# A change to a kernel

A Trainium2 kernel in raw Bass. Each change is traced through the code before it is run; then its result is given, and at the end why.

## The inputs

From the reference program:

~~~python
D_MODEL = 1024
BATCH = 1
SEQ = 512
DEPTH = 1
NSA_HEADS = 8
NSA_KV_GROUPS = 2
NSA_HEAD_DIM = 64
CMP_LEN = 32
CMP_STRIDE = 16
CMP_HIDDEN = 256
SEL_BLOCK = 64
SEL_TOPK = 16
WINDOW = 512
MLA_HEADS = 8
MLA_NOPE = 64
MLA_ROPE = 32
MLA_V = 64
MLA_Q_RANK = 384
MLA_KV_RANK = 256
ROPE_THETA = 10000.0
D_FF = 4 * D_MODEL
Q_BLOCK = 128
EPS = 1e-6
FORCE_BONUS = 1000.0
NSA_HG = NSA_HEADS // NSA_KV_GROUPS
NSA_Q_DIM = NSA_HEADS * NSA_HEAD_DIM
NSA_KV_DIM = NSA_KV_GROUPS * NSA_HEAD_DIM
IN_SPLITS = (NSA_Q_DIM, NSA_KV_DIM, NSA_KV_DIM, NSA_KV_DIM, NSA_KV_DIM, NSA_KV_DIM, NSA_KV_DIM,
             3 * NSA_HEADS, MLA_Q_RANK, MLA_KV_RANK, MLA_ROPE, D_MODEL, D_MODEL)
IN_DIM = sum(IN_SPLITS)
CHUNK = 64
D_MIX = D_MODEL
D_SSM = D_MIX // 2
D_ATT = D_MIX - D_SSM
SSM_GROUP = 16
N_SSM_GROUPS = D_SSM // SSM_GROUP
SSM_STATE = 64
HEAD_DIM = 64
N_HEADS = D_ATT // HEAD_DIM
LEFT_CHUNKS = 8
BAND = (LEFT_CHUNKS + 1) * CHUNK
MAX_REL = 128
D_IN = D_SSM + 3 * D_ATT
def setup_inputs(seed=0):
    out = dict(first_inputs(seed))
    for name, value in second_inputs(seed + 1).items():
        if name != "x":
            out[name + "_2"] = value
    return out
def setup_inputs(seed=0):
    import zlib
    import numpy as np
    out = dict(_drawn_inputs(seed))
    spreads = {}
    factors = {'b_ada': 2.714,
     'g_mix': 4.721,
     'pe_ck': 8.0,
     'pe_cv': 4.979,
     'g_cq': 8.0,
     'g_ckv': 7.012,
     'ssm_lam_re_2': 200.0,
     'ssm_b_glu_2': 8.0,
     'g_mlp': 3.154,
     'ssm_lam_im_2': 36.632,
     'ssm_log_dt_2': 39.904,
     'ssm_b_re_2': 50.344,
     'ssm_b_im_2': 50.88,
     'ssm_c_re_2': 50.616,
     'ssm_c_im_2': 50.36}
    for name, (base, spread) in spreads.items():
        noise = np.random.default_rng([zlib.crc32(name.encode()), seed]).standard_normal(out[name].shape)
        drawn = base * np.exp(spread * noise) if base else spread * noise
        out[name] = __import__('jax').numpy.asarray(drawn.astype(out[name].dtype))
    for name, factor in factors.items():
        out[name] = (out[name] * factor).astype(out[name].dtype)
    return out
~~~

## The kernel

This version passes the check below. Parts that the changes do not touch are left out, as marked.

~~~python
import concourse.bass as bass
from concourse import mybir
from contextlib import ExitStack
import numpy as np
F32 = mybir.dt.float32
F32R = mybir.dt.float32r
I32 = mybir.dt.int32
ACT = mybir.ActivationFunctionType
ALU = mybir.AluOpType
AX = mybir.AxisListType
P = 128
T = 512
D = 1024
KD = D // P
TT = T // P
# ... lines 16 to 19 left out
HEADS, DH = 8, 64
MLA_SCALE = 96.0 ** -0.5
NCMP = 31
SSM_L = 8
SSM_C = T // SSM_L
# ... lines 25 to 43 left out
U_GLU = U_V2 + 4
# ... lines 45 to 56 left out
G_GLU = G_IN2 + 12
# ... lines 58 to 68 left out
def program(nc, a, out, scr, dbg=None):
    with ExitStack() as ctx:
        S = {}
        ATTS = {"nsa": 16, "mla": 8, "chk": 8}
        NORMS = {"n1": 8, "ncq": 3, "nckv": 2, "n2": 8, "n3": 8, "nssm": 4, "n4": 8}
        def since(name, value):
            who, _, what = name.partition("_")
            for group in (NORMS, ATTS):
                if who in group:
                    who_before = list(group)[:list(group).index(who)]
                    before = [group[k] for k in who_before]
                    split = sum(before) if group is NORMS else 0
                    if group is NORMS and what in ("h", "hi", "lo"):
                        return split + value
                    per = (lambda n: n if what in ("sq", "ac") else 1) if group is NORMS else \
                        (lambda n: {"o": n, "pta": 2 * n, "ptd": 2 * n}.get(what, 4 * n))
                    own = {"pta": 2 * ATTS["nsa"], "ptd": -2 * ATTS["nsa"]}.get(what, 0) if group is ATTS and who_before else 0
                    return sum(map(per, before)) + own + value
            return value
        def sem(name):
            who, _, what = name.partition("_")
            name = "norm_" + what if who in NORMS else "att_" + what if who in ATTS else name
            if name not in S:
                S[name] = ctx.enter_context(nc.semaphore(name))
            return S[name]
# ... lines 94 to 103 left out
        ident = keep("ident", [P, P])
        ones = keep("ones", [P, P])
# ... lines 106 to 108 left out
        stat = keep("stat", [P, 8, 4])
# ... lines 110 to 116 left out
        hb = keep("hb", [P, 2, T])
        xT = keep("xT", [P, KD, T])
        wraw = keep("wraw", [P, RING, D])
        whi = keep("whi", [P, RING, D], F32R)
        wlo = keep("wlo", [P, RING, D], F32R)
        H0 = base[0]
        hhi = keep("hhi", [P, KD, T], F32R)
        hlo = keep("hlo", [P, KD, T], F32R)
        X0 = base[0]
        K = 1024
        def x_at(name, kb, shape, dt=F32):
            return at(name, X0 + int(kb * K), shape, dt)
        diag = hb[:, 1, :]
        xs = at("xs", H0, [P, TT, D])
        qT = x_at("qT", 0, [P, 4, T])
        kdup = x_at("kdup", 8, [P, 2, 2, T])
        vnat = x_at("vnat", 16, [P, TT, 2, P])
        vblk = x_at("vblk", 20, [P, 2, 4, DH])
        kcT = x_at("kcT", 22, [P, 2, NCMP])
        gates = x_at("gates", 22.5, [P, TT, 24])
        qm = x_at("qm", 23, [P, HEADS, T])
        km = x_at("km", 39, [P, HEADS, T])
        vm = x_at("vm", 55, [P, TT, HEADS * DH])
        bias = x_at("bias", 63, [P, 4, T])
        cmask = x_at("cmask", 71, [P, T])
        onsa = x_at("onsa", 73, [P, TT, T])
        omla = x_at("omla", 81, [P, TT, T])
        ppb = x_at("ppb", 89, [P, 4, T])
        ptb = x_at("ptb", 97, [P, 4, T])
        sq = x_at("sq", 71, [P, 3, T])
# ... lines 147 to 154 stand in the diff
        cqlo = x_at("cqlo", 95, [P, 3, T], F32R)
        krot = x_at("krot", 101, [P, T])
        rope = x_at("rope", 103, [P, T])
        ckhi = x_at("ckhi", 63, [P, 2, T], F32R)
        cklo = x_at("cklo", 67, [P, 2, T], F32R)
# ... lines 160 to 183 left out
        xn = x_at("xn", 47, [P, TT, D])
        gfin = x_at("gfin", 93, [P, D])
        uT = x_at("uT", 0, [P, 4, SSM_L, SSM_C])
# ... lines 187 to 202 left out
        yatt = x_at("yatt", 88, [P, TT, T])
        yssm = x_at("yssm", 40, [P, 4, SSM_L, SSM_C])
        ygel = x_at("ygel", 8, [P, 4, T])
        ghi = x_at("ghi", 48, [P, 4, T], F32R)
        glo = x_at("glo", 56, [P, 4, T], F32R)
        ysg = x_at("ysg", 64, [P, 4, T])
# ... lines 209 to 231 left out
        ps = ctx.enter_context(nc.psum_tensor("ps", [P, 8, T], F32))
        def col(name, i=0):
            return vcol[:, VROWS[name][0] + i:VROWS[name][0] + i + 1]
# ... lines 235 to 238 left out
        def freed(eng, g, turn=0):
            eng.wait_ge(sem(f"t_free{g % 2}"), g // 2 + 1 + turn * (RING // 2))
# ... lines 241 to 273 left out
        def chunk_heads():
            return [dict(q=q2[64 * (h % 2):64 * (h % 2) + 64, h // 2, :], k=k2[64 * (h % 2):64 * (h % 2) + 64, h // 2, :],
                         v=lambda b, h=h: v2[:, b, 64 * h:64 * h + 64],
                         bias=bias2[:, h, :], scale=DH ** -0.5, o=yatt, h=h, gate=None, rescale=False)
                    for h in range(HEADS)]
        ATT = {"nsa": (nsa_heads(), ppb, ptb), "mla": (mla_heads(), ppb, ptb), "chk": (chunk_heads(), ppb2, ptb2)}
# ... lines 280 to 286 left out
        NORM = {"n1": (lambda k: xT[:, k, :], 8, sq), "ncq": (lambda k: zl[:, k, :], 3, sq),
                "nckv": (lambda k: zl[:, 3 + k, :], 2, sq), "n2": (lambda k: xT[:, k, :], 8, sq),
                "n3": (lambda k: xT[:, k, :], 8, sq3), "nssm": (lambda k: ysg[:, k, :], 4, sq2),
                "n4": (lambda k: xT[:, k, :], 8, sq)}
        AFTER = {"n1": (lambda k: gain[:, 0, k:k + 1], lambda k: mod(0, k), hhi, hlo),
                 "ncq": (lambda k: col("g_cq", k), None, cqhi, cqlo),
                 "nckv": (lambda k: col("g_ckv", k), None, ckhi, cklo),
                 "n2": (lambda k: gain[:, 1, k:k + 1], lambda k: mod(3, k), hhi, hlo),
                 "n3": (lambda k: gmix2[:, k:k + 1], None, hhi, hlo),
                 "nssm": (lambda k: col("norm_ssm_out_g_2", k), None, hhi, hlo),
                 "n4": (lambda k: col("norm_ffn_g_2", k), None, hhi, hlo)}
        block = ctx.enter_context(nc.Block())
        @block.sync
        def _(sp):
            def slot_free(u):
                if u >= RING:
                    sp.wait_ge(sem("w_lo"), u - RING + 1)
            def load(u, dst, src):
                sp.dma_start(dst, src).then_inc(sem(f"w_in{slot(u)}"), 16)
            def raw(u, lo=0, hi=D):
                return wraw[:, slot(u), lo:hi]
            sp.dma_start(xs[:], a["x"][0].rearrange("(t p) d -> p t d", p=P)).then_inc(sem("x_in"), 16)
            def load_a1(i):
# ... lines 310 to 322 stand in the diff
                    w = (i - 3) // 2
                    sp.wait_ge(sem("ada_used"), 8)
                    sp.wait_ge(sem("ada_pe"), 8)
                    for m in range(4):
                        sp.dma_start(cmpw[4 * w + m].rearrange("p (k n) -> p k n", k=4),
                                     a[("w_ck1", "w_cv1")[w]][0].rearrange("(k p) n -> p k n", p=P)[:, 4 * m:4 * m + 4, :]
                                     ).then_inc(sem(f"ada_in{2 + w}"), 16)
# ... lines 330 to 346 left out
            for n in range(KD):
# ... lines 348 to 356 left out
                if n == 0:
                    for m in range(64):
                        part, k, half = 2 + m // 16, m // 2 % 8, m % 2
                        if m >= 2:
                            sp.wait_ge(sem("ada2_used"), m - 1)
                        c = D * part + T * half
                        sp.dma_start(aring2[:, m % 2, :], a["w_ada"][0][P * k:P * k + P, c:c + T]
                                     ).then_inc(sem(f"ada_in{m % 2}"), 16)
            def columns(u0, n, src):
                with loop(sp, n // RING) as i:
                    for j in range(RING):
                        sp.wait_ge(sem("w_lo"), u0 + RING * i + j - RING + 1)
# ... lines 369 to 371 left out
            def rows(u0, n, src):
                with loop(sp, n // RING) as i:
                    for j in range(RING):
                        sp.wait_ge(sem("w_lo"), u0 + RING * i + j - RING + 1)
# ... lines 376 to 396 left out
            with loop(sp, NF2 // 2) as i:
                for j in range(4):
                    u = U_GU + j
                    sp.wait_ge(sem("w_lo"), U_GU + 4 * i + j - RING + 1)
# ... lines 401 to 403 left out
            for t in range(TT):
                sp.wait_ge(sem("o_ready"), t + 1)
                sp.dma_start(out[0, P * t:P * t + P, :], xn[:, t, :]).then_inc(sem("stored"), 16)
            sp.wait_ge(sem("stored"), 16 * TT)
# ... lines 408 to 414 left out
        def _(pool):
# ... lines 416 to 431 left out
            TTo, TS, CP = pool.tensor_tensor, pool.tensor_scalar, pool.tensor_copy
            def STT(out, in0, scalar, in1, op0, op1):
                part = pv[0:16, 22, :] if out.shape[-1] == P else dtl[0:16, 6, :]
                link(TS(part, in0, scalar, None, op0))
                return TTo(out=out, in0=part, in1=in1, op=op1)
# ... lines 437 to 444 left out
            pool.wait_ge(sem("km_rope"), HEADS)
# ... lines 446 to 449 left out
            pool.dma_start(scr["relp"], bass.AP(scr["rel"].tensor, 0, [[0, P], [640, HEADS], [1, 640]])).then_inc(sem("relp_out"), 16)
# ... lines 451 to 592 left out
            for m in range(4):
                freed(pool, G_IN2 + m)
                pool.dma_start(scr["u"][m], uT[:, m, :, :]).then_inc(sem("u_out"), 16)
# ... lines 596 to 609 left out
            for m in range(4):
                for g in range(8):
                    pool.dma_start(yssm[16 * g:16 * g + 16, m, :, :],
                                   bass.AP(scr["y"].tensor, (8 * m + g) * SSM_C, [[32 * SSM_C, 16], [16 * 32 * SSM_C, SSM_L], [1, SSM_C]])
                                   ).then_inc(sem("y_in"), 16)
# ... lines 615 to 618 left out
        def _(pe):
# ... lines 620 to 641 left out
            def norm_spread(nm):
                pe.wait_ge(sem(nm + "_dg"), since(nm + "_dg", 1))
                pe.matmul(ps[:, 7, :], ones[:, :], diag, start=True, stop=True).then_inc(sem(nm + "_r"), 1)
# ... lines 645 to 647 left out
            def attention(nm):
                heads, pb, tb = ATT[nm]
                N = 4 * len(heads)
                for s in range(N + 3):
# ... lines 652 to 666 left out
                    if 0 <= r < N:
# ... lines 668 to 671 left out
                        for kb in range(r % 4 + 1):
                            last = pe.transpose(ps[:, 4 + r % 2, P * kb:P * kb + P], pb[:, r % 4, P * kb:P * kb + P], ident[:, :])
# ... lines 674 to 687 left out
            for k in range(KD):
                if k >= 2:
                    pe.wait_ge(sem(("xt_ev", "xt_ev2")[k % 2]), k // 2)
                for t in range(TT):
                    last = pe.transpose(ps[:, 2 + k % 2, P * t:P * t + P], xs[:, t, P * k:P * k + P], ident[:, :])
                last.then_inc(sem("xt_t"), 1)
            pe.wait_ge(sem("vec_in"), 16 * 6)
            pe.wait_ge(sem("vec2_in"), 16 * (len(VROWS) - 6 + 2))
            pe.transpose(ps[:, 4, 0:NV], vrow[0:NV, 0, :], ident[0:NV, 0:NV])
            pe.transpose(ps[:, 4, NV:NV + 32], vrow[0:32, 1, :], ident[0:32, 0:32]).then_inc(sem("vec_t"), 1)
# ... lines 698 to 707 stand in the diff
                    norm_rows("n1")
                if k == 6:
# ... lines 710 to 716 stand in the diff
                pe.wait_ge(sem("parb_in"), 16 * 6)
                for i in range(7):
                    pe.transpose(ps[:, 2, 16 * i:16 * i + 16], pv[0:16, i, :], ident[0:16, 0:16])
                for c in range(2):
                    for m in range(4):
                        last = pe.transpose(ps[:, (3, 6)[c], P * m:P * m + P], craw[:, c, m, :, :].rearrange("p r n -> p (r n)"), ident[:, :])
                last.then_inc(sem("par_t"), 1)
            def ssm_chunk(qq):
# ... lines 725 to 727 left out
                for c in range(2):
                    for i in range(4):
                        last = pe.transpose(ps[:, 2 + c, P * i:P * i + P], w1t[:, c, i, :], ident[:, :])
# ... lines 731 to 733 left out
                        last = pe.matmul(ps[0:32, 4, P * i:P * i + P], bpair[:, c, 4 * qq + i, :, :].rearrange("p g h -> p (g h)"),
                                         cpw[:, c, i, 0:8, :].rearrange("p j h -> p (j h)"), start=(c == 0), stop=(c == 1))
                last.then_inc(sem("kk_t"), 1)
            def compress():
                for w in range(2):
# ... lines 739 to 745 stand in the diff
                                last = pe.matmul(ps[:, 2 + half, 0:62],
                                                 cmpw[4 * w + i][:, 256 * m + P * half:256 * m + P * half + P],
                                                 flat[:, w, 4 * i + m, :],
                                                 start=(i == 0 and m == 0), stop=(i == 3 and m == 3))
# ... lines 750 to 762 left out
            for i in range(len(A1_COLS)):
# ... lines 764 to 766 left out
                dense(u, g, hhi, hlo, ready="n1_lo" if i == 0 else None).then_inc(sem("tile"), 1)
                if i == 6:
                    for br in range(2):
                        freed(pe, G_A1 + 4 + br)
                        for t in range(TT):
                            last = pe.transpose(ps[:, 2 + br, P * t:P * t + P], zv[:, br, P * t:P * t + P], ident[:, :])
# ... lines 773 to 778 left out
            dense(u, g, hhi, hlo).then_inc(sem("tile"), 1)
# ... lines 780 to 846 left out
            for n in range(KD):
                for j in range(2):
# ... lines 849 to 851 left out
                    dense(u, g, hhi, hlo).then_inc(sem("tile"), 1)
# ... lines 853 to 918 left out
            pe.matmul(ps[:, 6, :], ones[:, :], hb[:, 0, :], start=True, stop=True).then_inc(sem("xf_r"), 1)
# ... lines 920 to 928 left out
            dense_loop(U_IN2 + 8, G_IN2 + 8, 4, hhi, hlo)
            pe.wait_ge(sem("s_ev"), 4)
            for i in range(4):
                u = U_V2 + i
                unit_ready(u)
                for t in range(TT):
                    for k in range(2):
                        last = mm3(ps[:, 2 + t, :], hhi[:, 2 * i + k, P * t:P * t + P], hlo[:, 2 * i + k, P * t:P * t + P],
# ... lines 937 to 951 left out
            freed(pe, G_GLU - 1)
            attention("chk")
            for i in range(4):
                u, g = U_GLU + i // 2, G_GLU + i
                unit_ready(u)
                bank_free(g)
# ... lines 958 to 971 stand in the diff
            norm_sum("n4")
            for t in range(TT):
                for half in range(2):
                    i = 2 * t + half
                    if i >= 4:
                        pe.wait_ge(sem("xn_ev"), i - 3)
                    for k in range(4):
                        last = pe.transpose(ps[:, 2 + i % 4, P * k:P * k + P], xT[:, 4 * half + k, P * t:P * t + P], ident[:, :])
                    last.then_inc(sem("xn_t"), 1)
            dense_loop(U_GU, G_GU, 2 * NF2, hhi, hlo, ("n4_lo", KD))
# ... lines 982 to 984 left out
        def _(act):
            A = act.activation
            def split_hi(u):
# ... lines 988 to 991 left out
                A(whi[:, slot(u), :], wraw[:, slot(u), :], ACT.Copy).then_inc(sem("w_hi"), 1)
            def split_hi_turn(u, i, name, value):
                act.wait_ge(sem(f"w_in{slot(u)}"), 16 * w_count(u) + 16 * i)
                act.wait_ge(sem(name), value)
                A(whi[:, slot(u), :], wraw[:, slot(u), :], ACT.Copy).then_inc(sem("w_hi"), 1)
            def ssm_out(qq):
# ... lines 998 to 1005 left out
                for c in range(2):
                    A(stg[:, c, :, :].rearrange("p q n -> p (q n)"), ps[:, 2 + c, :], ACT.Copy).then_inc(sem("stg_ev"), 1)
                act.wait_ge(sem("kk_t"), qq + 1)
                A(kst[0:32, :, :].rearrange("p g n -> p (g n)"), ps[0:32, 4, :], ACT.Copy).then_inc(sem("stg_ev"), 1)
# ... lines 1010 to 1013 left out
            def nxt(u):
                if u + AHEAD < U_END:
                    split_hi(u + AHEAD)
            def norm_square(nm, k):
# ... lines 1018 to 1020 left out
                A(buf[:, k % 3, :], src(k), ACT.Square).then_inc(sem(nm + "_sq"), 1)
            def norm_root(nm, width):
                act.wait_ge(sem(nm + "_st"), since(nm + "_st", 1))
                A(stat[:, 1, :], ps[:, 6, 0:4], ACT.Sqrt, scale=1.0 / width, bias=eps[:, 0:1]).then_inc(sem(nm + "_rt"), 1)
# ... lines 1025 to 1043 left out
            def attention(nm):
                heads, pb, tb = ATT[nm]
                N = 4 * len(heads)
                for s in range(N + 2):
                    if s < N:
# ... lines 1049 to 1055 left out
                        A(pb[:, s % 4, 0:w], ps[:, score_bank(s), 0:w], ACT.Exp, bias=smax[:, s % 4:s % 4 + 1], scale=-1.0,
                          accum_out=rsum[:, (s // 4) % 2, b:b + 1]).then_inc(sem(nm + "_p"), 1)
                    r = s - 2
                    if r >= 0 and turned(nm, r)[0] == nm + "_pta":
# ... lines 1060 to 1063 left out
                        A(tb[:, r % 4, 0:w], ps[:, 4 + r % 2, 0:w], ACT.Copy).then_inc(sem(nm + "_pta"), 1)
            act.dma_start(ident[:], a["identity"]).then_inc(sem("ident_in"), 16)
# ... lines 1066 to 1068 left out
            for k in range(0, KD, 2):
                act.wait_ge(sem("xt_t"), k + 1)
                A(xT[:, k, :], ps[:, 2, :], ACT.Copy).then_inc(sem("xt_ev"), 1)
            act.wait_ge(sem("ones_ok"), 2)
            norm_squares("n1", D, lambda k: act.wait_ge(sem(("xt_ev", "xt_ev2")[k % 2]), k // 2 + 1))
# ... lines 1074 to 1076 left out
            for i in range(len(A1_COLS)):
                u, g, c = U_A1 + i, G_A1 + i, A1_COLS[i]
                nxt(u)
                if c in (C_KC, C_VC):
                    w = i
                    act.wait_ge(sem("tile"), g + 1)
                    for gr in range(2):
                        A(x2[0:64, w, gr, :], ps[64 * gr:64 * gr + 64, bank(g), :], ACT.Copy).then_inc(sem("x2"), 1)
# ... lines 1085 to 1100 left out
                if i == 4:
# ... lines 1102 to 1108 left out
                    A(kcT[:].rearrange("p g n -> p (g n)"), ps[:, 4, 0:62], ACT.Copy).then_inc(sem("cmp_free"), 1)
# ... lines 1110 to 1139 left out
            A(cpt[:, 0:4, :].rearrange("p b n -> p (b n)"), ps[:, 4, :], ACT.Copy).then_inc(sem("cpt"), 1)
            act.wait_ge(sem("oc_t"), 1)
            A(onsa[:, 0, :], ps[:, 6, :], ACT.Copy)
            A(onsa[:, 1, :], ps[:, 7, :], ACT.Copy).then_inc(sem("oc_ev"), 1)
            attention("nsa")
            attention("mla")
            for i in range(8):
                act.wait_ge(sem("ot_t"), i + 1)
                A(othi[:, i, :], ps[:, 4 + i % 2, :], ACT.Copy).then_inc(sem("ot_hi"), 1)
            for n in range(KD):
# ... lines 1150 to 1158 left out
                A(yhi[:, n, :], ym[:, 2, :], ACT.Copy).then_inc(sem("y_hi"), 1)
# ... lines 1160 to 1186 left out
            def f_hi(nm, j, idx, counted):
                if counted:
                    act.wait_ge(sem(nm + "_used"), since(nm + "_used", idx - 1))
                A(fhi[:, j % 2, :], ff[:, idx, :] if isinstance(idx, int) else ff[:, bass.ds(idx, 1), :].rearrange("p a t -> p (a t)"),
                  ACT.Copy).then_inc(sem(nm + "_hi"), 1)
# ... lines 1192 to 1206 left out
            for k in range(KD):
                act.wait_ge(sem("fc2_evac"), k + 1)
                A(sq3[:, k, :], xT[:, k, :], ACT.Square).then_inc(sem("n3_sq"), 1)
            act.wait_ge(sem("n3_ms"), 1)
            A(stat[:, 1, :], stat[:, 6, :], ACT.Sqrt, scale=1.0 / D, bias=eps[:, 1:2]).then_inc(sem("n3_rt"), 1)
            A(stat[:, 3, :], ps[:, 0, 0:4], ACT.Sqrt, scale=1.0 / D, bias=eps[:, 0:1]).then_inc(sem("xf_rt"), 1)
            split_hi(U_IN2 + AHEAD - 1)
            norm_hi("n3")
            for i in range(12):
                u, g = U_IN2 + i, G_IN2 + i
                nxt(u)
                if i < 4:
                    act.wait_ge(sem("tile"), g + 1)
                    free(A(uT[:, i, :, :].rearrange("p j c -> p c j"), ps[:, bank(g), :].rearrange("p (c j) -> p c j", j=SSM_L),
                           ACT.Copy), g)
                else:
                    copy_out((q2, k2)[(i - 4) // 4][:, i % 4, :], ps[:, bank(g), :], g)
                if i == 8:
                    act.wait_ge(sem("s_done"), 1)
                    for c in range(2):
                        for half in range(2):
                            A((sA, sB)[c][:, 8 * half:8 * half + 8, :].rearrange("p q c -> p (q c)"), ps[:, 2 + 2 * c + half, :],
                              ACT.Copy).then_inc(sem("s_ev"), 1)
            for i in range(4):
                nxt(U_V2 + i)
            act.wait_ge(sem("v2_t"), 4)
            for t in range(TT):
                A(v2[:, t, :], ps[:, 2 + t, :], ACT.Copy).then_inc(sem("v2_ev"), 1)
            for m in range(4):
                act.wait_ge(sem("ssm_y"), 1)
                A(yg[:, 16 * (m % 2) + m // 2:16 * (m % 2) + 16:2, :], ps[:, 2 + m, :].rearrange("p (q c) -> p q c", q=8),
                  ACT.Copy).then_inc(sem("yg_ev"), 1)
            attention("chk")
            for m in range(4):
                act.wait_ge(sem("yk"), m + 1)
                A(ygel[:, m, :].rearrange("p (c j) -> p c j", j=SSM_L), yssm[:, m, :, :].rearrange("p j c -> p c j"),
                  ACT.Gelu_apprx_tanh).then_inc(sem("gel"), 1)
# ... lines 1244 to 1263 stand in the diff
            for i in range(8):
                act.wait_ge(sem("xn_t"), i + 1)
                A(xn[:, i // 2, 512 * (i % 2):512 * (i % 2) + 512], ps[:, 2 + i % 4, :], ACT.Copy).then_inc(sem("xn_ev"), 1)
            def silu(i, j):
                if j % 2 == 0:
                    g = G_GU + j
                    act.wait_ge(sem("tile"), G_GU + RING * i + j + 1)
                    freed(act, G_GU + j + 1 - RING, i)
                    free(A(rb[:, j // 2, :], ps[:, bank(g), :], ACT.Silu), g)
            hi_loop(U_GU, G_GU, 2 * NF2, silu)
            freed(act, G_GU + 2 * NF2 - 1)
            rows_hi(U_DN, NF2, "f2")
            for t in range(TT):
                act.wait_ge(sem("xo"), 2 * t + 2)
                A(ff[:, 2 * (t % 2):2 * (t % 2) + 2, :].rearrange("p a b -> p (a b)"), xn[:, t, :], ACT.Square,
                  accum_out=stat[:, 5, t:t + 1]).then_inc(sem("row_sq"), 1)
                act.wait_ge(sem("row_ms"), 1 + t + 1)
                A(stat[:, 6, t:t + 1], stat[:, 7, t:t + 1], ACT.Sqrt).then_inc(sem("row_rt"), 1)
        @block.vector
        def _(dve):
# ... lines 1284 to 1286 left out
                i.then_inc(sem("dve_chain"), 1)
                dve.wait_ge(sem("dve_chain"), chain[0])
            TTo, TS, STT, CP = dve.tensor_tensor, dve.tensor_scalar, dve.scalar_tensor_tensor, dve.tensor_copy
            def split_lo(u):
                dve.wait_ge(sem("w_hi"), u + 1)
                TTo(out=wlo[:, slot(u), :], in0=wraw[:, slot(u), :], in1=whi[:, slot(u), :].bitcast(F32),
                    op=ALU.subtract).then_inc(sem("w_lo"), 1)
            def nxt(u):
                if u + AHEAD < U_END:
                    split_lo(u + AHEAD)
            def norm_add(nm, k):
# ... lines 1298 to 1303 left out
                TTo(out=hb[:, 0, :], in0=buf[:, 0, :] if k == 1 else hb[:, 0, :], in1=buf[:, k % 3, :], op=ALU.add
# ... lines 1305 to 1308 left out
            def diagonal(rows):
                return TTo(out=diag.rearrange("p (t n) -> p t n", t=TT), in0=ident[:, :].unsqueeze(1).to_broadcast([P, TT, P]),
                           in1=rows.unsqueeze(2).to_broadcast([P, TT, P]), op=ALU.mult)
            def norm_inverse(nm):
                dve.wait_ge(sem(nm + "_rt"), since(nm + "_rt", 1))
                link(dve.reciprocal(stat[:, 0, :], stat[:, 1, :]))
                diagonal(stat[:, 0, :]).then_inc(sem(nm + "_dg"), 1)
            def norm_apply(nm):
# ... lines 1317 to 1319 left out
                for k in range(n + 1):
                    if k < n:
                        if k >= 2:
                            dve.wait_ge(sem(nm + "_lo"), since(nm + "_lo", k - 1))
                        STT(out=hb[:, k % 2, :], in0=src(k), scalar=mul(k), in1=ps[:, 7, :], op0=ALU.mult, op1=ALU.mult
                            ).then_inc(sem(nm + "_h"), 1)
                    if k >= 1:
                        dve.wait_ge(sem(nm + "_hi"), since(nm + "_hi", k))
                        if add is None:
                            e = TTo(out=lo[:, k - 1, :], in0=hb[:, (k - 1) % 2, :], in1=hi[:, k - 1, :].bitcast(F32), op=ALU.subtract)
                        else:
                            e = STT(out=lo[:, k - 1, :], in0=hb[:, (k - 1) % 2, :], scalar=add(k - 1), in1=hi[:, k - 1, :].bitcast(F32),
                                    op0=ALU.add, op1=ALU.subtract)
                        e.then_inc(sem(nm + "_lo"), 1)
                dve.wait_ge(sem(nm + "_lo"), since(nm + "_lo", n))
            def attention(nm):
# ... lines 1336 to 1344 stand in the diff
                            e = TS(ada2[:, half, :], aring2[:, half, :], col("c", k), None, ALU.mult)
                        else:
                            dve.wait_ge(sem("ada2_used"), s - 1)
                            e = STT(out=ada2[:, half, :], in0=aring2[:, half, :], scalar=col("c", k), in1=ada2[:, half, :],
                                    op0=ALU.mult, op1=ALU.add)
                        e.then_inc(sem("ada2_used"), 1)
                    if s < N:
                        hd, b = heads[s // 4], s % 4
                        w = P * (b + 1)
                        if hd["rescale"] and b == 0:
                            link(TS(bias[:].rearrange("p h n -> p (h n)"), bias[:].rearrange("p h n -> p (h n)"), 1.0 / 16.0, None, ALU.mult))
# ... lines 1356 to 1358 left out
                        dve.tensor_tensor_reduce(out=ps[:, score_bank(s), 0:w], in0=ps[:, score_bank(s), 0:w], in1=hd["bias"][:, T - w:T],
                                                 scale=-hd["scale"], scalar=3e38, op0=ALU.add, op1=ALU.min,
                                                 accum_out=smax[:, s % 4:s % 4 + 1]).then_inc(sem(nm + "_s"), 1)
# ... lines 1362 to 1371 left out
            def finish(nm, heads, i):
# ... lines 1373 to 1383 left out
                else:
                    t_ = hb[:, 0, 0:4 * DH].rearrange("p (b d) -> p b d", b=4)
# ... lines 1386 to 1389 left out
            dve.memset(ones[:], 1.0).then_inc(sem("ones_ok"), 1)
# ... lines 1391 to 1395 left out
                CP(xT[:, k, :], ps[:, 3, :]).then_inc(sem("xt_ev2"), 1)
            dve.wait_ge(sem("vec_t"), 1)
            CP(vcol[:, :], ps[:, 4, 0:NV + 32]).then_inc(sem("vec_ok"), 1)
            dve.wait_ge(sem("vec_ok"), 1)
            gf = vcol[:, VROWS["g_final"][0]:VROWS["g_final"][0] + KD]
# ... lines 1401 to 1413 stand in the diff
                    norm_add("n1", 2 * k)
                    norm_add("n1", 2 * k + 1)
                if k == 5:
                    norm_inverse("n1")
            split_lo(0)
            split_lo(1)
            dve.wait_ge(sem("ada_t"), 1)
            dve.wait_ge(sem("ada_pe"), KD)
            link(TTo(out=modc[:, 0:8], in0=ps[:, 5, 0:8], in1=vcol[:, 0:8], op=ALU.add))
            link(TTo(out=modc[:, 8:16], in0=ps[:, 4, 0:8], in1=vcol[:, 8:16], op=ALU.add))
            STT(out=gain[:, 0, :], in0=modc[:, 8:16], scalar=1.0, in1=vcol[:, VROWS["g_mix"][0]:VROWS["g_mix"][0] + 8],
# ... lines 1425 to 1429 left out
            link(TS(rel[0:8, 383:640], rel[0:8, 383:640], DH ** 0.5, None, ALU.mult))
            link(dve.memset(rel[0:8, 0:383], 0.0))
            TS(rel[0:8, 0:383], rel[0:8, 0:383], rel[0:8, 383:384], None, ALU.add).then_inc(sem("rel_ok"), 1)
# ... lines 1433 to 1442 left out
            def compress_in(w):
                dve.wait_ge(sem("x2"), 3 * (w + 1))
                freed(dve, G_A1 + w)
# ... lines 1446 to 1481 left out
            TTo(out=hb[64:96, 1, :], in0=ps[96:128, bank(15), :], in1=rope[96:128, :], op=ALU.mult).then_inc(sem("krot"), 1)
            dve.wait_ge(sem("krot"), 2)
            TTo(out=krot[64:96, :], in0=krot[64:96, :], in1=hb[64:96, 1, :], op=ALU.add).then_inc(sem("krot"), 1)
# ... lines 1485 to 1520 left out
            TTo(out=cs[:], in0=cs[:], in1=cst[:, 0, :].unsqueeze(2).to_broadcast([P, 32, NCMP]), op=ALU.subtract).then_inc(sem("cs"), 1)
# ... lines 1522 to 1543 left out
            for i in range(8):
                dve.wait_ge(sem("ot_hi"), i + 1)
                TTo(out=otlo[:, i, :], in0=ps[:, 4 + i % 2, :], in1=othi[:, i, :].bitcast(F32), op=ALU.subtract).then_inc(sem("ot_lo"), 1)
            for n in range(KD):
# ... lines 1548 to 1564 left out
                TTo(out=ylo[:, n, :], in0=ym[:, 2, :], in1=yhi[:, n, :].bitcast(F32), op=ALU.subtract).then_inc(sem("y_lo"), 1)
            def lo_loop(u0, n, evac):
                with loop(dve, n // RING) as i:
                    for j in range(RING):
                        dve.wait_ge(sem("w_hi"), u0 + RING * i + j + AHEAD + 1)
                        s = slot(u0 + j + AHEAD)
                        TTo(out=wlo[:, s, :], in0=wraw[:, s, :], in1=whi[:, s, :].bitcast(F32), op=ALU.subtract).then_inc(sem("w_lo"), 1)
# ... lines 1572 to 1594 left out
            def f_lo(nm, j, idx):
                dve.wait_ge(sem(nm + "_hi"), since(nm + "_hi", idx + 1))
                TTo(out=flo[:, j % 2, :], in0=ff[:, idx, :] if isinstance(idx, int) else at1(ff, idx),
                    in1=fhi[:, j % 2, :].bitcast(F32), op=ALU.subtract).then_inc(sem(nm + "_lo"), 1)
            def rows_lo(u0, n, nm):
# ... lines 1600 to 1603 left out
                with loop(dve, turns) as i:
                    for j in range(4):
# ... lines 1606 to 1608 left out
                        TTo(out=wlo[:, s, :], in0=wraw[:, s, :], in1=whi[:, s, :].bitcast(F32), op=ALU.subtract).then_inc(sem("w_lo"), 1)
# ... lines 1610 to 1622 left out
            for n in range(KD):
                dve.wait_ge(sem("f1_bank"), n + 1)
                STT(out=xT[:, n, :], in0=ps[:, n, :], scalar=mod(5, n), in1=xT[:, n, :], op0=ALU.mult, op1=ALU.add).then_inc(sem("fc2_evac"), 1)
# ... lines 1626 to 1631 left out
            STT(out=stat[:, 6, :], in0=stat[:, 5, :], scalar=EPS, in1=ps[:, 6, 0:4], op0=ALU.mult, op1=ALU.add).then_inc(sem("n3_ms"), 1)
# ... lines 1633 to 1635 left out
            TTo(out=hb[:, 0, :].rearrange("p (t n) -> p t n", t=TT), in0=ident[:, :].unsqueeze(1).to_broadcast([P, TT, P]),
                in1=stat[:, 4, :].unsqueeze(2).to_broadcast([P, TT, P]), op=ALU.mult).then_inc(sem("xf_dg"), 1)
# ... lines 1638 to 1669 left out
            def turn_back():
# ... lines 1671 to 1677 left out
                link(TTo(out=vB[:, :, W], in0=tA[:, :, W], in1=tB[:, :, W], op=ALU.subtract))
# ... lines 1679 to 1684 left out
            def turn_forth():
                link(TTo(out=vA[:], in0=twr[:], in1=tA[:], op=ALU.mult))
                link(TTo(out=vB[:], in0=twi[:], in1=tB[:], op=ALU.mult))
                link(TTo(out=sB[:], in0=vA[:], in1=vB[:], op=ALU.subtract))
# ... lines 1689 to 1691 left out
            for i in range(12):
                u, g = U_IN2 + i, G_IN2 + i
                nxt(u)
                if i < KD:
                    STT(out=xT[:, i, :], in0=xT[:, i, :], scalar=col("g_final", i), in1=ps[:, 6, :], op0=ALU.mult, op1=ALU.mult)
# ... lines 1697 to 1701 left out
                if i == 10:
                    scan()
                if i == 11:
                    turn_forth()
            for i in range(4):
# ... lines 1707 to 1725 stand in the diff
            link(dve.reciprocal(stat[:, 3, :], stat[:, 4, :]))
# ... lines 1727 to 1738 stand in the diff
            norm_apply("nssm")
            residual_lo(U_OUT2, G_OUT2, "n4", None)
            dve.sem_inc(sem("fc2b_free"), 1)
            def gate_up(i, j):
                if j % 2 == 1:
                    g = G_GU + j
                    dve.wait_ge(sem("tile"), G_GU + RING * i + j + 1)
                    freed(dve, g - 1, i)
# ... lines 1747 to 1751 left out
            for t in range(TT):
# ... lines 1753 to 1756 left out
                dve.wait_ge(sem("row_sq"), 4 + t + 1)
                TS(stat[:, 7, t:t + 1], stat[:, 5, t:t + 1], 1.0 / D, EPS, ALU.mult, ALU.add).then_inc(sem("row_ms"), 1)
                dve.wait_ge(sem("row_rt"), 1 + t + 1)
                link(dve.reciprocal(stat[:, 4, t:t + 1], stat[:, 6, t:t + 1]))
                STT(out=xn[:, t, :], in0=xn[:, t, :], scalar=stat[:, 4, t:t + 1], in1=gfin[:, :], op0=ALU.mult, op1=ALU.mult).then_inc(sem("o_ready"), 1)
_INS = ["x", "c", "w_ada", "b_ada", "g_mix", "w_in", "pe_ck", "w_ck1", "w_ck2", "pe_cv", "w_cv1", "w_cv2", "g_cq", "w_uq",
        "g_ckv", "w_uk", "w_uv", "w_o_nsa", "w_o_mla", "w_out", "g_mlp", "w_fc1", "w_fc2", "g_final", "norm_mix_g_2",
        "w_in_2", "ssm_lam_re_2", "ssm_lam_im_2", "ssm_log_dt_2", "ssm_b_re_2", "ssm_b_im_2", "ssm_c_re_2",
        "ssm_c_im_2", "ssm_d_2", "ssm_w_glu_2", "ssm_b_glu_2", "attn_rel_bias_2", "norm_ssm_out_g_2",
        "norm_att_out_g_2", "w_out_2", "norm_ffn_g_2", "w_gate_2", "w_up_2", "w_down_2", "norm_final_g_2"]
# ... lines 1767 to 1801 left out
~~~

## The check

Each version is built for the chip and then run in the instruction-level simulator with its race detector on. The run must end, and the outputs must be finite and agree with the reference within bounds. A version can fail by a data race, a semaphore race, a deadlock, NaN or inf, wrong values, a read of memory that it has not written, or a refusal by the build. The simulator fills memory that was never written with NaN and refuses most reads of bytes that still belong to an earlier tile. The race detector takes semaphore waits and drains, with what follows from them, as order. Queue order serves between TensorE's matmuls and transposes, except in the row-tile case below; on another engine it does not order a compute instruction's write after an earlier compute instruction's read, whatever the distance. It also counts as data races, when nothing orders them, two engines on one PSUM bank and 32-partition quadrant, reads included; two matmuls from different row tiles of one tiling mode into one bank and quadrant; and two Pool instructions in which different Q7 cores both read or both write the same 16 partitions, the cores being counted from each operand's start partition. A wait on an engine's compute instruction covers its earlier compute instructions. Most reads of SBUF or PSUM bytes last written under another tensor's name are refused, padding included.

## Change 1, to the kernel above

~~~diff
--- before.py
+++ after.py
@@ -147,8 +147,8 @@
         x2 = x_at("x2", 73, [P, 2, 2, T])
         flat = x_at("flat", 81, [P, 2, 16, 62])
         cmpw = [x_at(f"cmpw{i}", kb, [P, D]) for i, kb in enumerate((89, 93, 97, 101, 0, 4, 39, 43))]
-        aring = x_at("aring", 0, [P, 4, D])
-        ada1 = x_at("ada1", 81, [P, 1, D])
+        aring = x_at("aring", 0, [P, 4, 2 * D])
+        ada1 = x_at("ada1", 81, [P, D])
         aring2 = x_at("aring2", 85, [P, 2, T])
         ada2 = x_at("ada2", 81, [P, 2, T])
         cqhi = x_at("cqhi", 89, [P, 3, T], F32R)
@@ -310,13 +310,13 @@
                 u = U_A1 + i
                 slot_free(u)
                 load(u, raw(u).rearrange("p (k n) -> p k n", k=KD), win[:, :, A1_COLS[i]:A1_COLS[i] + P])
-            for n in range(16):
-                if n >= 4:
-                    sp.wait_ge(sem(("ada_used", "ada_pe")[n % 2]), (n - 4) // 2 + 1)
-                sp.dma_start(aring[:, n % 4, :], a["w_ada"][0][P * (n // 2):P * (n // 2) + P, D * (n % 2):D * (n % 2) + D]
-                             ).then_inc(sem(f"ada_in{n % 4}"), 16)
-                if n in (7, 11, 15):
-                    load_a1((n - 7) // 4)
+            for k in range(KD):
+                if k >= 4:
+                    sp.wait_ge(sem("ada_used"), k - 3)
+                    sp.wait_ge(sem("ada_pe"), k - 3)
+                sp.dma_start(aring[:, k % 4, :], a["w_ada"][0][P * k:P * k + P, 0:2 * D]).then_inc(sem(f"ada_in{k % 4}"), 16)
+                if k in (3, 5, 7):
+                    load_a1((k - 3) // 2)
             for i in range(3, len(A1_COLS)):
                 load_a1(i)
                 if i in (3, 5):
@@ -698,10 +698,9 @@
             pe.wait_ge(sem("vec_ok"), 1)
             pe.wait_ge(sem("ones_ok"), 1)
             for k in range(KD):
-                n_ = 2 * k + 1
-                pe.wait_ge(sem(f"ada_in{n_ % 4}"), 16 * (n_ // 4 + 1))
+                pe.wait_ge(sem(f"ada_in{k % 4}"), 16 * (k // 4 + 1))
                 for n in range(KD):
-                    last = pe.matmul(ps[:, 4, n:n + 1], aring[:, n_ % 4, P * n:P * n + P], col("c", k),
+                    last = pe.matmul(ps[:, 4, n:n + 1], aring[:, k % 4, D + P * n:D + P * n + P], col("c", k),
                                      start=(k == 0 and n == 0), stop=(k == KD - 1), skip_group_check=True)
                 last.then_inc(sem("ada_pe"), 1)
                 if k == 4:
@@ -710,7 +709,7 @@
                     norm_spread("n1")
             pe.wait_ge(sem("ada_used"), KD)
             for n in range(KD):
-                last = pe.matmul(ps[:, 5, n:n + 1], ada1[:, 0, P * n:P * n + P], ones[:, 0:1], start=True, stop=True)
+                last = pe.matmul(ps[:, 5, n:n + 1], ada1[:, P * n:P * n + P], ones[:, 0:1], start=True, stop=True)
             last.then_inc(sem("ada_t"), 1)
             def parameters():
                 pe.wait_ge(sem("par"), 1)
@@ -739,7 +738,7 @@
                     pe.wait_ge(sem("flat"), w + 1)
                     if w == 1:
                         pe.wait_ge(sem("hid"), 4)
-                    pe.wait_ge(sem(f"ada_in{2 + w}"), 16 * (4 + 4))
+                    pe.wait_ge(sem(f"ada_in{2 + w}"), 16 * (2 + 4))
                     for i in range(4):
                         for m in range(4):
                             for half in range(2):
@@ -958,14 +957,15 @@
                 if i == 0:
                     pe.wait_ge(sem("g_lo"), 4)
                 dense(u, g, ghi, glo, kt=4, off=P * (i % 2), stride=2 * P).then_inc(sem("tile"), 1)
-            for i in range(4):
-                if i >= 2:
-                    pe.wait_ge(sem("ya_hb"), i - 1)
-                for t in range(TT):
-                    if i == 0:
-                        pe.wait_ge(sem("ya_n"), t + 1)
-                    last = pe.transpose(ps[:, 4 + i % 2, P * t:P * t + P], yatt[:, t, P * i:P * i + P], ident[:, :])
-                last.then_inc(sem("ya_t"), 1)
+                if i % 2 == 1:
+                    for m in (i - 1, i):
+                        if m >= 2:
+                            pe.wait_ge(sem("ya_hb"), m - 1)
+                        for t in range(TT):
+                            if m == 0:
+                                pe.wait_ge(sem("ya_n"), t + 1)
+                            last = pe.transpose(ps[:, 4 + m % 2, P * t:P * t + P], yatt[:, t, P * m:P * m + P], ident[:, :])
+                        last.then_inc(sem("ya_t"), 1)
             pe.wait_ge(sem("chk_o"), since("chk_o", 8))
             norm_sum("nssm")
             dense_loop(U_OUT2, G_OUT2, KD, hhi, hlo, ("nssm_lo", 4))
@@ -1244,20 +1244,22 @@
             for m in range(4):
                 act.wait_ge(sem("gel"), m + 1)
                 A(ghi[:, m, :], ygel[:, m, :], ACT.Copy).then_inc(sem("g_hi"), 1)
+            act.wait_ge(sem("chk_o"), since("chk_o", HEADS))
+            for t in range(TT):
+                A(hb[:, t % 2, :], yatt[:, t, :], ACT.Square, accum_out=stat[:, 2, t:t + 1]).then_inc(sem("row_sq"), 1)
+                act.wait_ge(sem("row_sq"), t + 1)
+            act.wait_ge(sem("row_ms"), 1)
+            A(stat[:, 4, :], stat[:, 3, :], ACT.Sqrt).then_inc(sem("row_rt"), 1)
             for i in range(4):
                 g = G_GLU + i
                 if i % 2 == 0:
                     nxt(U_GLU + i // 2)
                 act.wait_ge(sem("tile"), g + 1)
                 free(A(ysg[:, i, :], ps[:, bank(g), :], ACT.Sigmoid, bias=col("ssm_b_glu_2", i)), g)
-            for t in range(TT):
-                A(hb[:, t % 2, :], yatt[:, t, :], ACT.Square, accum_out=stat[:, 2, t:t + 1]).then_inc(sem("row_sq"), 1)
-                act.wait_ge(sem("row_sq"), t + 1)
-            act.wait_ge(sem("row_ms"), 1)
-            A(stat[:, 4, :], stat[:, 3, :], ACT.Sqrt).then_inc(sem("row_rt"), 1)
-            for i in range(4):
-                act.wait_ge(sem("ya_hb"), i + 1)
-                A(hhi[:, 4 + i, :], hb[:, i % 2, :], ACT.Copy).then_inc(sem("ya_hi"), 1)
+                if i % 2 == 1:
+                    for m in (i - 1, i):
+                        act.wait_ge(sem("ya_hb"), m + 1)
+                        A(hhi[:, 4 + m, :], hb[:, m % 2, :], ACT.Copy).then_inc(sem("ya_hi"), 1)
             norm_squares("nssm", 512, lambda k: act.wait_ge(sem("ysg"), k + 1))
             norm_hi("nssm")
             residual_hi(U_OUT2, G_OUT2, "n4")
@@ -1336,9 +1338,15 @@
                 heads, _, tb = ATT[nm]
                 N = 4 * len(heads)
                 for s in range(N + 4):
+                    if nm == "chk" and s == 28:
+                        dve.wait_ge(sem("y_in"), 16 * 32)
+                        for m in range(4):
+                            STT(out=yssm[:, m].rearrange("p j c -> p (j c)"), in0=uT[:, m].rearrange("p j c -> p (j c)"),
+                                scalar=col("ssm_d_2", m), in1=yssm[:, m].rearrange("p j c -> p (j c)"),
+                                op0=ALU.mult, op1=ALU.add).then_inc(sem("yk"), 1)
                     if nm == "nsa" and s < 64:
                         part, k, half = s // 16, s // 2 % 8, s % 2
-                        dve.wait_ge(sem(f"ada_in{s % 2}"), 16 * (4 + s // 2 + 1))
+                        dve.wait_ge(sem(f"ada_in{s % 2}"), 16 * (2 + s // 2 + 1))
                         if k == 0:
                             if part:
                                 dve.wait_ge(sem("ada2_t"), part)
@@ -1401,13 +1409,12 @@
             TTo(out=gsq[:], in0=gf, in1=gf, op=ALU.mult)
             TTo(out=gmix2[:], in0=gf, in1=vcol[:, VROWS["norm_mix_g_2"][0]:VROWS["norm_mix_g_2"][0] + KD], op=ALU.mult)
             for k in range(KD):
-                n = 2 * k
-                dve.wait_ge(sem(f"ada_in{n % 4}"), 16 * (n // 4 + 1))
+                dve.wait_ge(sem(f"ada_in{k % 4}"), 16 * (k // 4 + 1))
                 if k == 0:
-                    e = TS(ada1[:, 0, :], aring[:, n % 4, :], col("c", k), None, ALU.mult)
+                    e = TS(ada1[:, :], aring[:, k % 4, 0:D], col("c", k), None, ALU.mult)
                 else:
                     dve.wait_ge(sem("ada_used"), k)
-                    e = STT(out=ada1[:, 0, :], in0=aring[:, n % 4, :], scalar=col("c", k), in1=ada1[:, 0, :],
+                    e = STT(out=ada1[:, :], in0=aring[:, k % 4, 0:D], scalar=col("c", k), in1=ada1[:, :],
                             op0=ALU.mult, op1=ALU.add)
                 e.then_inc(sem("ada_used"), 1)
                 if k < 4:
@@ -1707,19 +1714,9 @@
                 nxt(U_V2 + i)
             dve.wait_ge(sem("bias2_ok"), 1)
             attention("chk")
-            dve.wait_ge(sem("y_in"), 16 * 32)
-            for m in range(4):
-                STT(out=yssm[:, m].rearrange("p j c -> p (j c)"), in0=uT[:, m].rearrange("p j c -> p (j c)"), scalar=col("ssm_d_2", m),
-                    in1=yssm[:, m].rearrange("p j c -> p (j c)"), op0=ALU.mult, op1=ALU.add).then_inc(sem("yk"), 1)
             for m in range(4):
                 dve.wait_ge(sem("g_hi"), m + 1)
                 TTo(out=glo[:, m, :], in0=ygel[:, m, :], in1=ghi[:, m, :].bitcast(F32), op=ALU.subtract).then_inc(sem("g_lo"), 1)
-            for i in range(4):
-                g = G_GLU + i
-                if i % 2 == 0:
-                    nxt(U_GLU + i // 2)
-                freed(dve, g)
-                TTo(out=ysg[:, i, :], in0=ysg[:, i, :], in1=ygel[:, i, :], op=ALU.mult).then_inc(sem("ysg"), 1)
             dve.wait_ge(sem("row_sq"), 4)
             TS(stat[:, 3, :], stat[:, 2, :], 1.0 / 512, EPS, ALU.mult, ALU.add).then_inc(sem("row_ms"), 1)
             dve.wait_ge(sem("row_rt"), 1)
@@ -1727,12 +1724,19 @@
             for t in range(TT):
                 TS(yatt[:, t, :], yatt[:, t, :], stat[:, 3, t:t + 1], None, ALU.mult).then_inc(sem("ya_n"), 1)
             for i in range(4):
-                dve.wait_ge(sem("ya_t"), i + 1)
-                if i >= 2:
-                    dve.wait_ge(sem("ya_lo"), i - 1)
-                TS(hb[:, i % 2, :], ps[:, 4 + i % 2, :], col("norm_att_out_g_2", i), None, ALU.mult).then_inc(sem("ya_hb"), 1)
-                dve.wait_ge(sem("ya_hi"), i + 1)
-                TTo(out=hlo[:, 4 + i, :], in0=hb[:, i % 2, :], in1=hhi[:, 4 + i, :].bitcast(F32), op=ALU.subtract).then_inc(sem("ya_lo"), 1)
+                g = G_GLU + i
+                if i % 2 == 0:
+                    nxt(U_GLU + i // 2)
+                freed(dve, g)
+                TTo(out=ysg[:, i, :], in0=ysg[:, i, :], in1=ygel[:, i, :], op=ALU.mult).then_inc(sem("ysg"), 1)
+                if i % 2 == 1:
+                    for m in (i - 1, i):
+                        dve.wait_ge(sem("ya_t"), m + 1)
+                        if m >= 2:
+                            dve.wait_ge(sem("ya_lo"), m - 1)
+                        TS(hb[:, m % 2, :], ps[:, 4 + m % 2, :], col("norm_att_out_g_2", m), None, ALU.mult).then_inc(sem("ya_hb"), 1)
+                        dve.wait_ge(sem("ya_hi"), m + 1)
+                        TTo(out=hlo[:, 4 + m, :], in0=hb[:, m % 2, :], in1=hhi[:, 4 + m, :].bitcast(F32), op=ALU.subtract).then_inc(sem("ya_lo"), 1)
             dve.wait_ge(sem("ya_lo"), 4)
             norm_adds("nssm")
             norm_inverse("nssm")
~~~

### Trace

1. The hunks in order.
 - Tiles: `aring` grows from `[P, 4, D]` to `[P, 4, 2 * D]` at kb 0, so 16 KiB becomes 32 KiB. `ada1` loses a unit axis.
 - Sync: 16 loads of 4 KiB become 8 loads of 8 KiB on `ada_in0..3`; `load_a1` is called at k 3, 5, 7.
 - PE: the ada matmuls index `aring[:, k % 4, D + ...]`; `ada1` is 2-D; the `cmpw` wait becomes 16*(2+4).
 - PE GLU: the `yatt` transposes into banks 4/5 go between the GLU tiles.
 - ACT: row statistics move before the sigmoids, with a new wait on `chk_o`; the `ya_hi` copies move into the sigmoid loop.
 - DVE attention: the `yk` block moves to s == 28 of "chk", and the `ada_in` base becomes 2.
 - DVE ada loop: same re-indexing. DVE tail: the `ysg` products are interleaved with the `ya` pairs.

2. Ada loads, values. The old n covered row block n//2 and column half n%2. The new load k brings columns 0 to 2047 of row block k. DVE takes `0:D`, the old even half, and PE takes `D + P * n`, the old odd half. At k = 7, n = 7 the slice is 1920 to 2048, inside the row. The values match.

3. Ada slots. k = 0..3 have no wait. k = 4 refills slot 0 after `ada_used` >= 1 and `ada_pe` >= 1; both readers of load 0 are then complete. k = 7 refills slot 3 after both reach 4, and load 3 was the fourth. Reads: k = 0 waits `ada_in0` >= 16, k = 4 waits 32, k = 7 waits `ada_in3` >= 32. Two loads on one semaphore are never in flight together, because the second follows both consumers of the first. No mixed increments here.

4. Later users of those semaphores. Each now ends the ada phase at 32. `cmpw` adds four loads on `ada_in2` or `ada_in3`: 32 + 64 = 96 = 16*(2+4), the full sum, so no partial count is used. `ada_in0/1`: the wait for s = 0 is 16*(2+0+1) = 48 and for s = 63 is 16*(2+31+1) = 544; 32 loads each give 32 + 512 = 544. These loads come after the sync engine's wait for `ada_used` and `ada_pe` >= 8, so no ada waiter is still open.

5. `load_a1` at k = 3, 5, 7 gives (k-3)//2 = 0, 1, 2, then `range(3, ...)` continues. All eight ada loads are still issued before `load_a1(3)`. Can k = 4 stall for ever? It needs DVE's and PE's first ada step, which need load 0 and the vector data, and stand behind the x transposes and their copies. PE's `norm_rows("n1")` at k == 4 needs ACT squares and DVE adds, which rest on xT. No cycle.

6. Space of the wider `aring`. It newly covers kb 16 to 32: `vnat`, `vblk`, `kcT`, `gates` and part of `qm`. Is any of these written before the last ada read? `kcT` is copied by ACT at A1 step 4, and the values of `vnat` and `gates` come from A1 tiles. A1 tiles need `hhi` and `n1_lo`, and that normalisation uses `gain`, which DVE forms after `dve.wait_ge(sem("ada_pe"), KD)` and its own `ada_used` chain. So those writes follow. A clearing of `vblk`, or a parameter buffer placed there (lines 160 to 183), is not printed. `cmpw4/5` at kb 0 and 4 are loaded after both counts reach 8. The top, 32 KiB, stops short of `km` at 39, `x2` at 73 and `ada1` at 81.

7. The moved `yk` block. DVE at s = 28 waits `y_in` >= 512: 4 times 8 DMAs of 16 is 512. Does that arrive without DVE's later steps? ACT does the four `yg_ev` copies before its `attention("chk")`, and they hang on `ssm_y`. The Pool DMAs follow; lines 596 to 609, with their waits, are left out. Nothing printed makes them depend on the attention's end. Operands are SBUF tensors of 512 columns with a [P, 1] scalar, the same instruction as before, and ACT reads `yssm` after `yk`.

8. What `yk` gave up. ACT's gelu formerly started after all of DVE's attention; now it may start once ACT's own loop ends, while PE still does the last PV matmuls and DVE the last `finish`. The newly early writes are `ygel` (kb 8 to 16) and `ghi` (48 to 56). Of the printed names, `uT` is 0 to 8, `yssm` 40 to 48, `yatt` 88 to 96: none overlap. `q2`, `k2` and `bias2` are spent by then, since ACT's last exponential waits for the last score. `v2` and `ptb2` may still be read; their places stand in left-out lines. `glo` is DVE's, after its loop. `hb` and `ysg` come after the `chk_o` wait.

9. The `chk_o` wait. `since("chk_o", 8)` is 16 + 8 + 8 = 32, one per head. ACT reads `yatt` after it. The increment line is left out; PE already waits for the same count before reusing bank 6, which fits an increment by DVE's `finish`. `HEADS` is 8.

10. Row statistics. ACT: squares on `hb[t % 2]`, each with a wait on itself, then `row_ms`. DVE: attention, `g_lo`, then `row_sq` >= 4, `row_ms`, `row_rt`, reciprocal, `ya_n`. ACT issues `g_hi` before the squares, so DVE's `g_hi` waits are met. PE's first GLU tile needs `g_lo` >= 4, given before the `row_sq` wait.

11. GLU interleave, by hand. PE tiles 0 and 1; transposes m = 0, 1 after `ya_n` 1..4 into banks 4, 5. ACT: sigmoid 0, 1, then wait `ya_hb` 1. DVE: products 0, 1, then `ya_t` 1, write `hb[0]`, `ya_hb` = 1. ACT copies, `ya_hi` = 1, DVE writes `hlo`. Same for m = 1. PE tile 2 needs the bank freed by sigmoid 0, already given; its unit needs a split, which DVE and ACT issue AHEAD of use. ACT sigmoid 2, 3, then `ya_hb` 3. PE m = 2 waits `ya_hb` >= 1, so DVE has read bank 4; m = 3 waits 2. DVE m = 2 writes `hb[0]` after `ya_hi` 1 and `ya_lo` 1. The last trip ends at `ya_lo` 4. Every wait points backwards in a common order, so no cycle.

12. Banks 4 and 5 before m = 0: ACT's last attention copies precede its `row_sq`, and DVE awaits `row_sq` 4 before `ya_n`, which PE awaits. DVE's own copies precede too. ACT's reads of GLU banks use `bank(g)`, paired by the `g % 2` free semaphores; the definition is not printed, but sigmoids and transposes could already overlap in the earlier order.

13. Split waits. DVE's `nxt(U_GLU)` now comes after the row statistics, and so does ACT's. They prepare units beyond the GLU start by AHEAD. Neither engine needs those units for `row_rt` or `ya_n`, so no cycle forms.

14. Weighing. No printed line fails. The riskiest access is the early `ygel` and `ghi` write against the attention's last reads, followed by the wider `aring` over kb 16 to 32. The `gain` dependency closes the second for all printed writers; the printed layout shows no overlap for the first. A race from an unseen placement would be the likeliest fault. The forecast is a pass.

Verdict before the run: it passes the check (chance of passing: 68 in 100).

### Result

The version passed the check.

## Why change 1 passed

A near version failed with a data race:

~~~text
RaceCondition: Single-core race (core 0)
READ(yatt_149) without proper synchronization with prior op WRITE(yatt_149) which is DVE instruction #992, but this READ is only synchronized with DVE instructions through #990.
Prior Instruction I-10326 : DVE TensorTensor wait:S[dve_chain]>=180 out=[dt.float32@yatt_149_set+384:[[2048, 128], [512, 4], [1, 64]]] in=[dt.float32@ps_set+3072:[[4096, 128], [1, 256]], dt.float32@rinv_59_set:[[4, 128], [1, 4], [0, 64]]] op=AluOpType.mult  update:S[att_o]++1
[cut]
~~~

From that version to this one:

~~~diff
--- before.py
+++ after.py
@@ -1245,4 +1245,5 @@
                 act.wait_ge(sem("gel"), m + 1)
                 A(ghi[:, m, :], ygel[:, m, :], ACT.Copy).then_inc(sem("g_hi"), 1)
+            act.wait_ge(sem("chk_o"), since("chk_o", HEADS))
             for t in range(TT):
                 A(hb[:, t % 2, :], yatt[:, t, :], ACT.Square, accum_out=stat[:, 2, t:t + 1]).then_inc(sem("row_sq"), 1)
~~~

The change moves ACT's squares of `yatt` ahead of the sigmoids. In the kernel before the change, ACT reached the squares only after `act.wait_ge(sem("tile"), g + 1)`. PE's GLU tiles wait for `g_lo` at 4, and DVE issues the `g_lo` subtractions after `attention("chk")`. That chain ordered every `yatt` write before the squares. Moving `yk` to `s == 28` also removes the order that the Gelu waits once carried, because `yk` no longer follows all of DVE's attention.

The replacement is `act.wait_ge(sem("chk_o"), since("chk_o", HEADS))`. It waits for 16 + 8 + 8 = 32, the last head of "chk"; a wait on an engine's compute instruction covers its earlier compute instructions, so one wait covers all eight heads.

The near version lacks only this line. Its message names the pair's earlier half: DVE #992, a TensorTensor writing `yatt_149_set+384`, which is head 6 since 384 / 64 = 6, and updating `S[att_o]`. The reader was ordered only through #990. The reading instruction is cut from the message; it is likely the first square. Program order on ACT says nothing about DVE's progress. The rule comes from the check's semaphore order; the architecture page likewise says engines synchronise only through semaphores.

On a chip. No chip run of this version is shown, and a pass in the simulator leaves that open.

The trace in hindsight. Step 9 decided it: it counts the `chk_o` wait as 32 and sees that ACT reads `yatt` after it. It did not say what the move had removed, the order through `tile` and `g_lo`, and step 14 gave the rank of riskiest access to `ygel` and `ghi` instead of `yatt`. Step 12 is false in one clause: in the earlier order the sigmoids and the transposes could not overlap, because PE's transposes waited for `ya_n`, DVE raised `ya_n` only after `row_sq` at 4, and ACT raised `row_sq` after its four sigmoids. That overlap is new in this change. 

Steps 6, 7, 8, 11, 12 and 13 rested partly on left-out lines. Under the simulator the pass settles their doubts: the unseen buffers under the wider `aring`, the placing of `v2` and `ptb2`, the Pool waits before `y_in`, and the bank and split order. Step 9's guess that DVE's `finish` raises `chk_o` fits the message, where a DVE write of `yatt` updates `S[att_o]`; the message does not name the function.

To carry over. When a read is moved earlier on one engine, find which waits ordered it after another engine's last write, including waits carried through a third engine, and check that a wait for that last write now stands before the read.
